# A change to a kernel

A Trainium2 kernel in raw Bass. Each change is traced through the code before it is run; then its result is given, and at the end why.

## The inputs

From the reference program:

~~~python
D_MODEL = 2048
BATCH = 1
SEQ = 256
DEPTH = 2
DEC_BATCH = 8
DEC_SEQ = 8
PAST_LEN = 2048
PAGE_SIZE = 128
N_META = 16
EPS = 1e-6
MLSTM_HEADS = 4
MLSTM_DV = D_MODEL // MLSTM_HEADS
MLSTM_DK = MLSTM_DV // 2
MLSTM_CHUNK = 64
QK_WIDTH = MLSTM_HEADS * MLSTM_DK
V_WIDTH = MLSTM_HEADS * MLSTM_DV
MLSTM_IN_WIDTH = 2 * QK_WIDTH + 2 * V_WIDTH + 2 * MLSTM_HEADS
POOL_WINDOWS = (2, 4, 8, 16)
POOL_GROUPS = len(POOL_WINDOWS)
POOL_GROUP_DIM = D_MODEL // POOL_GROUPS
POOL_PAD = max(POOL_WINDOWS) - 1
D_FF = (8 * D_MODEL // 3 + 127) // 128 * 128
CONV_WIDTH = 3
CONV_PAD = CONV_WIDTH - 1
N_MLSTM_LAYERS = (DEPTH + 1) // 2
N_POOL_LAYERS = DEPTH // 2
kernel_name = 'mlstm_pool_hybrid_decode_step'
~~~

The reference program's inputs, by name, type and shape:

~~~text
x_prompt: float32 [1, 256, 2048]
x_sample: float32 [8, 8, 2048]
state_mlstm_C: float32 [1, 8, 4, 256, 512]
state_mlstm_n: float32 [1, 8, 4, 256]
state_mlstm_m: float32 [1, 8, 4]
state_pool: float32 [1, 8, 15, 2048]
state_ffn_conv: float32 [2, 8, 2, 5504]
meta_tokens: float32 [16, 2048]
norm_mix: float32 [2, 2048]
norm_ffn: float32 [2, 2048]
norm_final: float32 [2048]
w_mlstm_in: float32 [1, 2048, 6152]
b_mlstm_gate: float32 [1, 8]
g_mlstm_out: float32 [1, 2048]
w_mlstm_out: float32 [1, 2048, 2048]
w_pool: float32 [1, 4, 512, 512]
pool_scale: float32 [1, 2048]
w_up: float32 [2, 2048, 11008]
conv_w: float32 [2, 3, 5504]
conv_b: float32 [2, 5504]
w_down: float32 [2, 5504, 2048]
~~~

## The kernel

This version passes the check below. Parts that the changes do not touch are left out, as marked.

~~~python
from contextlib import ExitStack
import concourse.bass as bass
from concourse import mybir
F32 = mybir.dt.float32
F32R = mybir.dt.float32r
ALU = mybir.AluOpType
ACT = mybir.ActivationFunctionType
P = 128
D = 2048
KT = D // P
META, SEQ = 16, 256
NP = META + SEQ
NB, NS = 8, 8
T = NP + NB * NS
# ... lines 15 to 19 left out
FT = F // P
TOK = [(0, 128), (128, 128), (256, T - 256)]
TL = TOK[2][1]
PADW = 15
CW = 512
WARM = 22
SLOTS = 4
TA = 3 * 128
TWIN = 2 * 128 + 32
STRIPS, PER = 4, 2
X0, X1, X2, XW = 0, NP, NP + NP - 128, NP + NP - 128 + 128
SPANS = [(0, P), (P - PADW, P), (2 * P - 2 * PADW, T - 2 * P + 2 * PADW)]
OUTS = [(META - 2, P), (P, 2 * P - PADW), (2 * P - PADW, T)]
# ... lines 33 to 39 stand in the diff
N_PASS = FT // PASS_T
TAIL_T = FT - N_PASS * PASS_T
C_PASS = 4 * (KT // 2) + 4 * (PASS_T // 2)
LAST_T = PASS_T + TAIL_T
C_LAST = 6 * (KT // 2) + 4 * ((LAST_T + 1) // 2)
C_POOL = C_FFN0 + (N_PASS - 1) * C_PASS + C_LAST
C_FFN1 = C_POOL + 4 * 2
HB = 2 * N_PASS + 1
ROWS = 2 * NB + 2
C_END = C_FFN1 + (N_PASS - 1) * C_PASS + C_LAST
E_HEAD = 12 + 16
# ... lines 51 to 66 left out
        self.eng, self.sem, self.base, self.n = eng, sem, 0, 0
# ... lines 68 to 79 left out
def program(nc, I, O):
    with ExitStack() as ctx:
        def sb(name, shape, dt=F32):
            return ctx.enter_context(nc.sbuf_tensor(name, shape, dt))
        def sem(name):
            return ctx.enter_context(nc.semaphore(name))
        bank = [ctx.enter_context(nc.psum_tensor(f"bank{i}", [P, 512], F32)) for i in range(8)]
        SA, SB = bank[0:4], bank[4:8]
# ... lines 88 to 90 left out
        xh = sb("xh", [P, KT, T], F32R)
        xl = sb("xl", [P, KT, T], F32R)
        w_raw = sb("w_raw", [P, SLOTS, 2, CW])
        w_hi = sb("w_hi", [P, SLOTS, 2, CW], F32R)
        w_lo = sb("w_lo", [P, SLOTS, 2, CW], F32R)
        hh = sb("hh", [P, LAST_T, T], F32R)
        hl = sb("hl", [P, LAST_T, T], F32R)
        ident = sb("ident", [P, P])
        ones = sb("ones", [P, P])
        mask = sb("mask", [P, XW])
        par = sb("par", [P, 7 * KT])
# ... lines 102 to 162 left out
        xtok = view(0, 3 * D).rearrange("p (s n) -> p s n", n=D)
# ... lines 164 to 168 left out
        spent = view(9318, D // 2)
# ... lines 170 to 182 left out
        XT = [view(at, D, n) for at, (_, n) in zip((0, 3392, 5440), SPANS)]
        psto = view(7668, D, SPANS[2][1])
        mend = view(2880, 4 * (OUTS[2][1] - OUTS[2][0])).rearrange("p (f t) -> p f t", f=4)
        band, mixer, at = [], [], 9716
        for (c0, c1), (_, n) in zip(OUTS, SPANS):
            for tables in (band, mixer):
                tables.append(view(at, 4 * (c1 - c0), n).rearrange("p (w n) -> p w n", w=4))
                at += 4 * (c1 - c0)
        past = view(at, 4 * (OUTS[2][1] - OUTS[2][0]), NB * PADW).rearrange("p (w n) -> p w n", w=4)
        pbuf = view(13000, D, NB * PADW)
        ytok = view(7668, 3 * D).rearrange("p (s n) -> p s n", n=D)
        nsto = view(5620, DK, NB * H)
        npst = view(5876, DK, H)
        sums = {k: view(14758 if k == 1 else 15670, T) for k in range(1, 5)}
        def seqs(ap, pad=0):
            return ap.rearrange("p (b s) -> p b s", s=NS + pad)[:, :, pad:]
        raw_landed = [sem(f"raw_landed{s}") for s in range(SLOTS)]
        hi_done, lo_done, chunk_used = sem("hi_done"), sem("lo_done"), sem("chunk_used")
# ... lines 201 to 209 stand in the diff
        st_sq, st_squ = sem("square_ready"), sem("square_used")
        xh_done, xl_done = sem("xh_done"), sem("xl_done")
        ssq_ready, rms_mm, rt_ready, r_ready = sem("ssq_ready"), sem("rms_mm"), sem("rt_ready"), sem("r_ready")
        wgg_ready, gates_mm = sem("wgg_ready"), sem("gates_mm")
        row_abs, row_exp, row_ln, rows_ready = sem("row_abs"), sem("row_exp"), sem("row_ln"), sem("rows_ready")
        gcol_mm, gcol_a, gcol_em = sem("gcol_mm"), sem("gcol_a"), sem("gcol_em")
        mrow_ready, mb_ready, mb_read = sem("mrow_ready"), sem("mb_ready"), sem("mb_read")
        x_exp, pm_ready, qm_ready = sem("x_exp"), sem("pm_ready"), sem("qm_ready")
        s_ready, kt_ready, ps_ready, ktok_ready = sem("s_ready"), sem("kt_ready"), sem("ps_ready"), sem("ktok_ready")
        sig_done, vt_ready, vtok_high, vtok_low = sem("sig_done"), sem("vt_ready"), sem("vtok_high"), sem("vtok_low")
# ... lines 220 to 252 left out
        def _(sp):
            def chunk(c, k, parts):
                s = k % SLOTS
                if not (isinstance(c, int) and c + k < SLOTS):
                    sp.wait_ge(lo_done, c + (k - SLOTS + 1))
                for to, src in parts:
                    sp.dma_start(to(w_raw[:, s]), src).then_inc(raw_landed[s], 16)
            def by_row(w, k0, c0, n=CW):
                return [(lambda r, j=j: r[:, j, 0:n], w[:, bass.ds(k0 + j, 1), bass.ds(c0, n)].rearrange("p a n -> p (a n)"))
                        for j in range(2)]
            def one_row(w, k0, c0):
                return [(lambda r, j=j: r[:, 0, j * 256:j * 256 + 256],
                         w[:, bass.ds(k0, 1), bass.ds(c0 + j * 256, 256)].rearrange("p a n -> p (a n)"))
                        for j in range(2)]
            def x_piece(p):
                cols = PIECES[p]
                for rows, s, src in ((slice(0, META), 0, I["meta_tokens"]), (slice(META, P), 0, I["x_prompt"][0, 0:P - META]),
                                     (slice(0, P), 1, I["x_prompt"][0, P - META:2 * P - META]),
                                     (slice(0, META), 2, I["x_prompt"][0, 2 * P - META:SEQ]),
                                     (slice(META, TL), 2, I["x_sample"].rearrange("b s d -> (b s) d"))):
                    sp.dma_start(xtok[rows, s, cols], src[:, cols]).then_inc(in_x[p], 16)
# ... lines 274 to 286 stand in the diff
            with nc.allow_non_contiguous_dma(reason="40 gate biases and stabilisers"):
                sp.dma_start(bg[0:H, :], I["b_mlstm_gate"][0, 0:H].rearrange("(h a) -> h a", a=1)).then_inc(in_gate, 16)
                sp.dma_start(bg[32:32 + H, :], I["b_mlstm_gate"][0, H:2 * H].rearrange("(h a) -> h a", a=1)).then_inc(in_gate, 16)
                sp.dma_start(row[11][0:H, 0:NB], I["state_mlstm_m"][0].rearrange("b h -> h b")).then_inc(in_gate, 16)
            sp.dma_start(mb[:, :, :].rearrange("p b h -> p (b h)"),
                         I["state_mlstm_m"].rearrange("a b h -> a (b h)").to_broadcast([P, NB * H])).then_inc(in_gate, 16)
            qk_chunk(0, 0, 6)
            for i in range(2):
                sp.dma_start(ctok[:, 2 * i, :], I["conv_w"][i, 0:2].rearrange("j (k p) -> (j k) p", p=P)).then_inc(in_tab, 16)
                sp.dma_start(ctok[0:FT, 2 * i + 1, :], I["conv_w"][i, 2].rearrange("(k p) -> k p", p=P)).then_inc(in_tab, 16)
                sp.dma_start(ctok[FT:2 * FT, 2 * i + 1, :],
                             I["conv_b"][i].rearrange("(k p) -> k p", p=P)).then_inc(in_tab, 16)
            sp.dma_start(ntok, I["state_mlstm_n"][0].rearrange("b h k -> (b h) k")).then_inc(in_tab, 16)
            qk_chunk(0, 0, 7)
# ... lines 301 to 309 left out
            def head(h, c):
                if not isinstance(h, int):
                    for k in range(KT // 2):
                        qk_chunk(c, h, k)
# ... lines 314 to 350 left out
            def down(i, c, j, kd):
                k0 = 0
                for n in range(4):
                    if n == 0 and i == 0 and kd > PASS_T:
# ... lines 355 to 357 left out
                        sp.dma_start(psto, I["norm_mix"][1:2, :].to_broadcast([SPANS[2][1], D])).then_inc(in_gain, 16)
# ... lines 359 to 394 left out
                    sp.dma_start(to[:, q * 512:(q + 1) * 512], ytok[0:n, s, q * 512:(q + 1) * 512]).then_inc(stored, 16)
            sp.wait_ge(stored, 16 * (2 + 2 + 12))
            for b in range(NB):
                sp.wait_ge(c_stored[b], H * 16)
            sp.wait_ge(cst_stored, 16 * H)
            sp.wait_ge(tail_stored[0], 2 * 32 * (N_PASS + 1))
            sp.wait_ge(tail_stored[1], 2 * 32 * N_PASS)
        @block.tensor
        def _(pe):
            def split_products(out, kt, s, j, m, xhk, xlk, first, last):
                wh, wl = w_hi[:, s, j, m:m + P], w_lo[:, s, j, m:m + P]
# ... lines 406 to 413 stand in the diff
                    pe.wait_ge(lo_done, c + (k0 + i + 1))
                    if fresh:
                        fresh(2 * i)
                    for t in range(nt):
                        if i == 0 and free:
                            free(t)
                        if i == 0 and guard and t in guard:
                            pe.wait_ge(*guard[t])
                        for j in range(min(2, nkt - 2 * i)):
                            kt = 2 * i + j
                            mm_ = split_products(banks[t][:, c0:T], kt, s, j, t * P, xhi[:, kt, c0:T], xlo[:, kt, c0:T],
                                                 kt == 0, kt == nkt - 1)
                        if i == (nkt + 1) // 2 - 1 and t < nt - 1:
                            mm_.then_inc(acc_done, 1)
                    mm_.then_inc(chunk_used, 1)
            def after(e):
                return lambda t: pe.wait_ge(evac, e + (t + 1))
            def turned(n):
                if n % 3 < 2:
                    pe.wait_ge(st_ev, 2 + 2 * (n // 3) + n % 3)
# ... lines 434 to 450 stand in the diff
                turned(11)
                pe.wait_ge(wgg_ready, 1)
                for k in range(KT // 4):
                    for s in range(4):
                        kt = 4 * k + s
                        m_ = pe.matmul(SB[3][32 * s:32 * s + 32, 0:T], wgg[:, kt, :], x[:, kt, :], start=(k == 0),
                                       stop=(k == KT // 4 - 1), skip_group_check=True)
                m_.then_inc(gates_mm, 1)
            def row_scales():
                pe.wait_ge(rdiag_ready, 1)
                for s, (t0, n) in enumerate(TOK):
                    m_ = pe.matmul(SB[0][:, t0:t0 + n], ones[0:n, :], rdiag[0:n, s, 0:n], start=True, stop=True)
# ... lines 463 to 465 left out
            def parameters():
                pe.wait_ge(in_tab, 16 * 7)
                for i in range(2):
                    for s in range(2):
                        at = (2 * i + s) * 2 * FT
                        m_ = pe.transpose(SB[2][:, at:at + 2 * FT], ctok[:, 2 * i + s, :], ident[0:2 * FT, 0:2 * FT])
                m_.then_inc(st_tr, 1)
                for k in range(2):
                    m_ = pe.transpose(SB[3][:, k * 32:(k + 1) * 32], ntok[:, k * P:(k + 1) * P], ident[0:32, 0:32])
                m_.then_inc(st_tr, 1)
            pe.wait_ge(consts, 1)
            for _ in range(WARM):
# ... lines 478 to 483 stand in the diff
                pe.matmul(out, ones[:, :], sums[k], start=True, stop=True).then_inc(rms_mm, 1)
            def new_states(h, e):
                def products(r):
                    i, k = r // 2, r % 2
                    if r == 0:
                        pe.wait_ge(evac, e)
                        pe.wait_ge(wkb_ready, h + 1)
                    else:
                        pe.wait_ge(c_updated, 16 * h + 4 * r)
                    ks = slice(k * P, (k + 1) * P)
                    for n, (wk, vt) in enumerate(((wkb_h, vtok_h), (wkb_h, vtok_l), (wkb_l, vtok_h))):
                        for s in range(STRIPS):
                            own = slice(32 * s, 32 * s + 32)
# ... lines 497 to 499 left out
                return {at: (lambda r=r: products(r)) for r, at in enumerate((1, 2, 4, 5))}
            def head(h, c, e):
                first = h == 0
                def columns():
                    pe.wait_ge(rows_ready, 1)
                    pe.wait_ge(evac, e + 4)
                    for s in range(3):
                        cols = slice(s * P, s * P + P) if s < 2 else slice(0, P)
                        at = s * 8
                        pe.transpose(SA[1][:, at:at + 4], row[8][0:H, cols] if s < 2 else rpad[0], ident[0:H, 0:H])
                        m_ = pe.transpose(SA[1][:, at + 4:at + 8], mtrow[:, cols] if s < 2 else rpad[1], ident[0:H, 0:H])
                    m_.then_inc(gcol_mm, 1)
                    stabilisers(SA[3])
                def stabilisers(out):
                    pe.wait_ge(mrow_ready, h + 1)
                    pe.matmul(out[:, 0:T], ones[32:32 + H, :], mm[:, :], start=True, stop=True).then_inc(mb_ready, 1)
                def next_stabilisers():
# ... lines 517 to 523 stand in the diff
                else:
                    gemm(SA, c, 0, KT, 4, xh, xl, 0, free=after(e - 8), amid={**new_states(h - 1, e), 7: next_stabilisers})
                    guard = {t: (c_updated, 16 * h) for t in range(3)}
                    guard[3] = (mb_read, h + 1)
                def scores():
                    if first:
                        pe.wait_ge(gcol_a, 1)
                        pe.wait_ge(mb_read, 1)
                    pe.wait_ge(evac, e + 4)
                    for s, (out, t0, t1) in enumerate(((SA[0][:, X0:X1], 0, NP), (SA[0][:, X1:X2], P, NP),
                                                       (SA[3][:, 0:P], 2 * P, TA))):
                        for k in range(2):
                            m_ = pe.matmul(out, qk[:, 2 + k, s * P:(s + 1) * P], qk[:, k, t0:t1],
                                           start=(k == 0), stop=(k == 1))
                    m_.then_inc(s_ready, 1)
                    for k in range(2):
                        for s in range(3):
                            m_ = pe.transpose(SA[1 + k][:, s * P:(s + 1) * P], qk[:, 2 + k, s * P:(s + 1) * P], ident[:, :])
                    m_.then_inc(kt_ready, 1)
                def values():
                    pe.wait_ge(evac, e + 8)
                    for f in range(4):
                        for s in range(3):
                            m_ = pe.transpose(SB[f][:, s * P:(s + 1) * P], v[:, f, s * P:(s + 1) * P], ident[:, :])
# ... lines 548 to 584 left out
                def hidden():
                    pe.wait_ge(n_read, h + 1)
                    pe.wait_ge(hn_ready, 3 * h + 3)
                    for s, (t0, n) in enumerate(((0, P), (P, P), (2 * P, P))):
                        for f in range(4):
                            m_ = pe.transpose(SB[f][:, t0:t0 + n], hn[:, s, f * P:(f + 1) * P], ident[:, :])
                    m_.then_inc(ht_ready, 1)
                gemm(SB, c, 8, KT, 4, xh, xl, 0, free=None if first else after(e - 4), guard=guard,
                     amid={2: columns, 5: scores} if first else {2: scores})
                gemm(SA, c, 16, KT, 4, xh, xl, 0,
                     guard={0: (ps_ready, h + 1), 1: (ktok_ready, h + 1)},
                     amid={1: values, 3: own_numerators, 4: past_numerators, 7: hidden})
                pe.wait_ge(wkp_ready, h + 1)
                for k in range(2):
                    pe.wait_ge(evac, e + (8 + (3, 4)[k]))
                    for s in range(2):
                        ks = slice(k * P, (k + 1) * P)
                        weighted(SA[2 + k][:, :], wkp_h[:, s, ks], wkp_l[:, s, ks], s, s == 0, False)
                for n, (wk, vt) in enumerate(((wkp_h, vtok_h), (wkp_h, vtok_l), (wkp_l, vtok_h))):
                    for k in range(2):
                        tail = slice(32 * k, 32 * k + META)
# ... lines 606 to 608 left out
                guard = {2: (cst_ready, 2 * h + 1), 3: (cst_ready, 2 * h + 2)}
                for n in range(4):
                    gemm((SA, SB)[n % 2], c, 24 + 2 * n, 4, 4, hh, hl, 0,
                         free=after(e + 4 + 4 * n) if n >= 2 else None, guard=guard if n == 0 else None,
                         fresh=(lambda kt: pe.wait_ge(hl_ready, 4 * h + (kt + 2))) if n == 0 else None)
            def up(i, c, e, j, nq, nt):
                first = j == 0
                fresh = (lambda kt: pe.wait_ge(xl_done, (1 + i) * KT + kt + 2)) if first else None
                eb = 0
                k0 = 0
                for q in range(nq):
                    hj = i * HB + 2 * j + q
                    def history():
# ... lines 622 to 626 left out
                        pe.transpose(SB[2][:, 0:n], hb[0:n, :], ident[0:n, 0:n]).then_inc(hist_mm, 1)
                    amid = {} if q else {4: history}
                    if first and q == 0 and i == 0:
                        amid = {**new_states(H - 1, e), 7: history}
                    gemm(SA, c, k0, KT, nt, xh, xl, G0[i],
                         free=after(e + (eb - 8)), fresh=fresh if q == 0 else None,
                         guard={2: (tail_read, hj)} if q == 1 or j == N_PASS else None, amid=amid)
# ... lines 634 to 637 left out
                    guard = {} if q else {2: (hist_read, hj + 1)}
                    if first and q == 0:
                        guard[3] = (rt_ready, (2, 4)[i])
                    gemm(SB, c, k0, KT, nt, xh, xl, A0[i], free=after(e + (eb - 4)), guard=guard,
                         amid={4: lambda: tails(q, nt, hj + 1)})
                    k0 += KT // 2
                    eb += 2 * nt
            def down(i, c, e, j, n_q, nt, hj, amid_last=None):
                k0 = 0
                for n in range(4):
                    if n == 0:
                        free = lambda t: pe.wait_ge(evac, e - nt)
                    elif n == 1:
                        free = lambda t: pe.wait_ge(evac, e)
                    else:
                        free = after(e + (4 * n - 8))
                    gemm((SA, SB)[n % 2], c, k0, n_q, 4, hh, hl, A0[i], free=free, guard={2: (tail_read, hj)} if n == 0 else None,
                         fresh=(lambda kt: pe.wait_ge(hl_ready, 4 * H + i * FT + 8 * j + min(kt + 2, n_q))) if n == 0 else None,
                         amid={1: amid_last} if n == 3 and amid_last else None)
                    k0 += (n_q + 1) // 2
            def tails(q, nt, n):
                pe.wait_ge(last_ready, n)
                pe.transpose(SA[2][0:nt * ROWS, 0:P], last[:, q, 0:nt * ROWS], ident[:, :]).then_inc(tail_mm, 1)
            def turn(i):
                n, (c0, m) = i // 3, SPANS[i % 3]
# ... lines 663 to 669 left out
                for t in range(4):
                    m_ = pe.transpose(turn_bank[i][0:m, t * P:(t + 1) * P], x[:, 4 * n + t, c0:c0 + m], ident[:, :])
# ... lines 672 to 675 left out
            def pooling():
# ... lines 677 to 681 left out
                for s, (c0, m) in enumerate(SPANS):
                    out, cols, one = SB[3][0:m, s:s + 1], slice(c0, c0 + m), ones[:, 0:1]
                    pe.matmul(out, squares[2][:, 2, cols], one, start=True, stop=False)
                    used = pe.matmul(out, squares[2][:, 3, cols], one, start=False, stop=False)
                    m_ = pe.matmul(out, sums[2][:, cols], one, start=False, stop=True)
# ... lines 687 to 690 left out
                def mix(g):
# ... lines 692 to 697 left out
                    for t in range(4):
# ... lines 699 to 704 left out
                        ks = slice(kt * P, (kt + 1) * P)
# ... lines 706 to 710 left out
                def project(g):
                    free = [lambda t: pe.wait_ge(xt_read[(7 + t) % 2], (7 + t) // 2 + 1), lambda t: pe.wait_ge(pd_low, 13 + t),
                            after(E_POOL), after(E_POOL + 4)][g]
                    gemm((SA, SB)[g % 2], C_POOL, 2 * g, 4, 4, xh[:, 4 * g:4 * g + 4], xl[:, 4 * g:4 * g + 4], G0[1],
                         free=free, fresh=lambda kt: pe.wait_ge(pd_low, 4 * g + kt + 2))
# ... lines 716 to 719 left out
            def normalisers():
                pe.wait_ge(evac, E_END - 4)
                for k in range(2):
                    m_ = pe.transpose(SA[0][0:NB * H, k * P:(k + 1) * P], nT[:, k].rearrange("p b h -> p (b h)"), ident[:, :])
                m_.then_inc(no_mm, 1)
                for k in range(2):
                    m_ = pe.transpose(SA[1][0:H, k * P:(k + 1) * P], nP[:, k], ident[:, :])
# ... lines 727 to 740 left out
            for q in range(4):
                if q == 2:
# ... lines 743 to 745 left out
                    for s in range(3):
                        n = NB * NS if s == 2 else P
                        out, cols, one = SB[3][0:n, s:s + 1], slice(META + s * P, META + s * P + n), ones[:, 0:1]
                        pe.matmul(out, squares[4][:, 2, cols], one, start=True, stop=False)
                        pe.matmul(out, squares[4][:, 3, cols], one, start=False, stop=False)
                        m_ = pe.matmul(out, sums[4][:, cols], one, start=False, stop=True)
                    m_.then_inc(rms_mm, 1)
                for t in range(4):
                    kt = 4 * q + t
                    pe.wait_ge(y_ready, kt + 1)
                    for s in range(3):
# ... lines 757 to 767 left out
                        m_ = pe.transpose(YB[i % 8][0:n, t * P:(t + 1) * P], x[:, kt, META + s * P:META + s * P + n], ident[:, :])
# ... lines 769 to 771 left out
        def _(act):
            def hi(c, k):
# ... lines 774 to 777 left out
                if not (isinstance(c, int) and c + k < SLOTS):
                    act.wait_ge(chunk_used, c + (k - SLOTS + 1))
                nc.scalar.activation(w_hi[:, s], w_raw[:, s], ACT.Copy).then_inc(hi_done, 1)
# ... lines 781 to 783 left out
            def turned(i):
# ... lines 785 to 789 left out
                nc.scalar.activation(XT[s][:, n * CW:(n + 1) * CW], turn_bank[i][0:SPANS[s][1], :], ACT.Copy).then_inc(xt_read[0], 1)
            def hand_over(stage, n):
# ... lines 792 to 794 left out
                for kt in range(4 * n, 4 * n + 4):
                    act.wait_ge(evac, e + kt + 1)
                    if stage in (1, 3):
                        c0 = G0[stage // 2]
                        nc.scalar.activation(xh[:, kt, c0:], x[:, kt, c0:], ACT.Copy,
                                             scale=par[:, gain + kt:gain + kt + 1]).then_inc(xh_done, 1)
# ... lines 801 to 804 left out
                for kt in range(4 * n, 4 * n + 4):
                    g = par[:, gain + kt:gain + kt + 1]
                    if stage == 4 and n < 3:
                        act.wait_ge(st_sq, sq + kt + 1)
                        nc.scalar.activation(x[:, kt, META:], x[:, kt, META:], ACT.Copy, scale=g).then_inc(y_ready, 1)
            def first_squares(k0, k1):
                for kt in range(k0, k1):
                    if kt > 3:
                        act.wait_ge(st_squ, kt - 3)
                    nc.scalar.activation(squares[1][:, kt % 4], x[:, kt], ACT.Square).then_inc(st_sq, 1)
            def rms(ps, k):
                act.wait_ge(rms_mm, k)
                nc.scalar.activation(sums[k], ps[:, 0:T], ACT.Sqrt, bias=eps[:, :], scale=1.0 / D).then_inc(rt_ready, 1)
# ... lines 818 to 835 stand in the diff
                    nc.scalar.activation(spent[0:n, 0:cols.stop - cols.start], xtok[0:n, s, cols], ACT.Square,
                                         accum_out=parts[0:n, s, p:p + 1]).then_inc(row_sq, 1)
            at = 0
            for a in (I["norm_mix"], I["norm_ffn"], I["norm_final"].rearrange("(a n) -> a n", a=1), I["g_mlstm_out"],
                      I["pool_scale"]):
                n = a.shape[0] * KT
# ... lines 842 to 847 stand in the diff
            hi(0, 2)
            gather(1)
            x_high(1)
            hi(0, 3)
            gather(2)
            x_high(2)
            hi(0, 4)
            act.wait_ge(consts, 2)
            row_squares(0)
            hi(0, 5)
            row_squares(1)
            gather(3)
# ... lines 860 to 863 left out
            nc.scalar.activation(rtok[:, 1], rtok[:, 0], ACT.Sqrt, bias=eps[:, :], scale=1.0 / D).then_inc(rt_ready, 1)
            act.wait_ge(gates_mm, 1)
            nc.scalar.activation(gsum, SB[3][:, 0:T], ACT.Copy).then_inc(gates_read, 1)
# ... lines 867 to 878 left out
            def head(h, c, e):
# ... lines 880 to 885 left out
                else:
                    his(c, 10, 12)
                    act.wait_ge(gcol_a, 1)
                    nc.scalar.activation(gcol[:, :, 1], gcol[:, :, 1], ACT.Exp, scale=-1.0).then_inc(gcol_em, 1)
# ... lines 890 to 895 left out
                for k in range(2):
                    m_ = nc.scalar.activation(ktok[:, :, k * P:(k + 1) * P],
                                              SA[1 + k][:, 0:TA].rearrange("p (s n) -> p s n", n=P), ACT.Copy)
# ... lines 899 to 901 left out
                nc.scalar.activation(PS_h, PS, ACT.Copy).then_inc(ps_high, 1)
                his(c, 16, 20)
                for f in range(4):
                    act.wait_ge(vt_ready, 4 * h + f + 1)
                    nc.scalar.activation(vtok_h[:, :, f * P:(f + 1) * P],
                                         SB[f][:, 0:TA].rearrange("p (s n) -> p s n", n=P), ACT.Copy).then_inc(vtok_high, 1)
# ... lines 908 to 916 left out
                nc.scalar.activation(stat[:, 5], stat[:, 4], ACT.Sqrt, bias=eps[:, :], scale=1.0 / DV).then_inc(z_sqrt, 1)
# ... lines 918 to 920 left out
                nc.scalar.activation(wkp_h[:, 0], ktok[:, 0], ACT.Copy, scale=X[:, X1 - 1:X1])
                nc.scalar.activation(wkp_h[:, 1], ktok[:, 1], ACT.Copy, scale=X[:, X2 - 1:X2])
                nc.scalar.activation(wkp_h[:, 2], ktok[:, 2], ACT.Copy, scale=wtail[:, :]).then_inc(wkp_high, 1)
# ... lines 924 to 927 left out
                for f in range(4):
                    act.wait_ge(hf_ready, 4 * h + f + 1)
                    nc.scalar.activation(hh[:, f], hf[:, f], ACT.Copy).then_inc(hh_ready, 1)
# ... lines 931 to 933 left out
                for k in range(2):
                    nc.scalar.activation(Cst[:, k], SA[2 + k][:, :], ACT.Copy).then_inc(cst_ready, 1)
                act.wait_ge(wsum_ready, 2 * h + 2)
                act.wait_ge(wkp_ready, h + 1)
                for i in range(PER):
                    m_ = nc.scalar.activation(wkb_h[:, i], ktok[:, 2], ACT.Copy, scale=wsum[:, 4 + i:5 + i])
# ... lines 940 to 948 left out
            def up(i, c, e, j, nq, nt, h0=0):
# ... lines 950 to 952 left out
                for q in range(nq):
# ... lines 954 to 964 left out
                    if q == 0:
                        act.wait_ge(hist_mm, i * (N_PASS + 1) + j + 1)
                        if nq > 1:
                            if not (i == 0 and first):
                                act.wait_ge(hist_read, hj)
                            nc.scalar.activation(hist, SB[2][:, nt * 2 * NB:nq * nt * 2 * NB], ACT.Copy).then_inc(hist_kept, 1)
# ... lines 971 to 978 left out
                    nc.scalar.activation(E[:, 0:nt, 2 + NP:].rearrange("p f (b s) -> p f b s", s=NS + 2)[:, :, :, 0:2],
                                         past.rearrange("p (f b s) -> p f b s", b=NB, s=2),
                                         ACT.Copy).then_inc(hist_read, 1)
# ... lines 982 to 984 left out
                    for t in range(nt):
                        act.wait_ge(evac, e + (eb + t + 1))
                        nc.scalar.activation(Tt[:, t, a0:GW - 2], E[:, t, a0 + 2:GW], ACT.Identity,
                                             bias=cp[:, 3, 4 * q + t:4 * q + t + 1],
                                             scale=cp[:, 2, 4 * q + t:4 * q + t + 1]).then_inc(tap0_ready, 1)
# ... lines 990 to 996 left out
                    for t in range(nt):
                        act.wait_ge(evac, e + (eb + nt + t + 1))
                        nc.scalar.activation(hh[:, h0 + 4 * q + t, a0:], fh[:, t, a0:], ACT.Copy).then_inc(hh_ready, 1)
# ... lines 1000 to 1004 left out
            def last_down(i, c, k0):
                nd = (LAST_T + 1) // 2
                for n in range(4):
# ... lines 1008 to 1020 left out
                    if i == 1 and n == 2:
                        act.wait_ge(no_mm, 2)
                        nc.scalar.activation(nsto, SA[0][0:NB * H, 0:DK], ACT.Copy).then_inc(no_read, 1)
                        nc.scalar.activation(npst, SA[1][0:H, 0:DK], ACT.Copy).then_inc(no_read, 1)
# ... lines 1025 to 1031 left out
            def tails(i, j, q, nt, n):
# ... lines 1033 to 1037 left out
                nc.scalar.activation(tst[0:nt * ROWS, q], SA[2][0:nt * ROWS, 0:P], ACT.Copy).then_inc(tail_read, 1)
                act.wait_ge(tail_read, n)
                cols = bass.ds((j * 8 + 4 * q) * P, nt * P)
                act.dma_start(O["conv_prompt"][i, 0][:, cols].rearrange("r (t p) -> r t p", p=P),
                              tst[0:2 * nt, q]).then_inc(tail_stored[q], 16)
                act.dma_start(O["conv_sample"][i].rearrange("b r f -> (b r) f")[:, cols].rearrange("r (t p) -> r t p", p=P),
                              tst[2 * nt:ROWS * nt, q]).then_inc(tail_stored[q], 16)
            def pooling():
# ... lines 1046 to 1048 left out
                nc.scalar.activation(stat[:, 5, 0:2], SB[3][:, 0:2], ACT.Sqrt, bias=eps[:, :], scale=1.0 / D)
                nc.scalar.activation(stat[0:n, 5, 2:3], SB[3][0:n, 2:3], ACT.Sqrt, bias=eps[0:n, :],
                                     scale=1.0 / D).then_inc(rt_ready, 1)
                act.wait_ge(r_ready, 3)
                act.wait_ge(tables_ready, 1)
                nc.scalar.activation(mixer[1], band[1], ACT.Copy, scale=stat[:, 6, 1:2]).then_inc(mixer_a, 1)
# ... lines 1055 to 1057 left out
                def past_end(kt):
                    act.wait_ge(mixed, kt + 1)
                    nc.scalar.activation(mend[:, kt % 4], SB[kt % 4][:, T:2 * T - a], ACT.Copy).then_inc(mend_past, 1)
                def high(g):
                    for t in range(4):
# ... lines 1063 to 1066 left out
                        nc.scalar.activation(xh[:, kt, G0[1]:a], SB[t][:, G0[1]:a], ACT.Copy, scale=par[:, KT + kt:KT + kt + 1])
                        nc.scalar.activation(xh[:, kt, a:], mend[:, t], ACT.Copy).then_inc(xh_done, 1)
# ... lines 1069 to 1087 left out
            nc.scalar.activation(stat[:, 5, 0:2], SB[3][:, 0:2], ACT.Sqrt, bias=eps[:, :], scale=1.0 / D).then_inc(rt_ready, 1)
            nc.scalar.activation(stat[0:64, 5, 2:3], SB[3][0:64, 2:3], ACT.Sqrt, bias=eps[0:64, :], scale=1.0 / D).then_inc(rt_ready, 1)
            act.wait_ge(pool_stored, 48)
            act.wait_ge(r_ready, 5)
            for i in range(0, 12, 2):
# ... lines 1093 to 1095 left out
                nc.scalar.activation(ytok[0:n, s, q * 512:(q + 1) * 512], YB[i % 8][0:n, :], ACT.Copy,
                                     scale=stat[0:n, 6, s:s + 1]).then_inc(y_read[0], 1)
        @block.vector
        def _(dve):
            step = Chain(dve, dve_step)
            V = nc.vector
            def lo(c, k):
                s = k % SLOTS
                if isinstance(c, int) and c + k >= C_END:
                    return
                dve.wait_ge(hi_done, c + (k + 1))
                V.tensor_tensor(w_lo[:, s], w_raw[:, s], w_hi[:, s].bitcast(F32), ALU.subtract).then_inc(lo_done, 1)
            def los(c, k0, k1):
                for k in range(k0, k1):
                    lo(c, k)
            def x_low(stage, gain, c0, k0, k1):
                for kt in range(k0, k1):
                    dve.wait_ge(xh_done, stage * KT + kt + 1)
                    V.scalar_tensor_tensor(xl[:, kt, c0:], x[:, kt, c0:], par[:, gain * KT + kt:gain * KT + kt + 1],
                                           xh[:, kt, c0:].bitcast(F32), ALU.mult, ALU.subtract).then_inc(xl_done, 1)
            def inv_rms(k):
                dve.wait_ge(rt_ready, k)
                V.reciprocal(rbc[:, :], sums[k - 1]).then_inc(r_ready, 1)
                dve.wait_ge(r_ready, k)
            def summed(t, nt, a, c):
                if t < nt - 1:
                    dve.wait_ge(acc_done, a + (t + 1))
                else:
                    dve.wait_ge(chunk_used, c)
            def add_to_x(banks, n, c0, a, c):
                for t in range(4):
# ... lines 1127 to 1145 stand in the diff
            x_low(0, 0, 0, 8, 12)
            lo(0, 4)
            lo(0, 5)
            dve.wait_ge(in_gate, 16 * 5)
            dve.wait_ge(consts, 2)
            dve.wait_ge(st_ev, 1)
            V.tensor_tensor(wgg[:, :, 0:8], wgr, par[:, 0:KT].unsqueeze(2).to_broadcast([P, KT, 8]), ALU.mult).then_inc(wgg_ready, 1)
            gather(3)
            x_low(0, 0, 0, 12, 16)
            dve.wait_ge(row_sq, 9)
            step(V.tensor_tensor(rtok[:, 2], parts[:, :, 0], parts[:, :, 1], ALU.add))
            V.tensor_tensor(rtok[:, 0], rtok[:, 2], parts[:, :, 2], ALU.add).then_inc(row_sum, 1)
            lo(0, 6)
            dve.wait_ge(rt_ready, 1)
            step(V.reciprocal(rtok[:, 2], rtok[:, 1]))
            for s in range(3):
                m_ = V.tensor_scalar(rdiag[:, s], ident[:, :], rtok[:, 2, s:s + 1], None, ALU.mult)
            m_.then_inc(rdiag_ready, 1)
            lo(0, 7)
# ... lines 1165 to 1168 left out
            h4 = slice(0, H)
# ... lines 1170 to 1173 left out
            lo(0, 8)
            dve.wait_ge(st_tr, 14)
            V.tensor_copy(cpar[:, :].rearrange("p i a f -> p (i a f)"), SB[2][:, 0:8 * FT]).then_inc(st_ev, 1)
            dve.wait_ge(st_tr, 15)
            V.tensor_copy(nT[:, :, :, :].rearrange("p k b h -> p (k b h)"), SB[3][:, 0:64]).then_inc(st_ev, 1)
            lo(0, 9)
# ... lines 1180 to 1193 left out
            def head(h, c, e, a):
# ... lines 1195 to 1217 left out
                lo(c, 11)
                if first:
                    dve.wait_ge(gcol_mm, 1)
                    V.tensor_copy(gcol[:, :].rearrange("p s a h -> p (s a h)"), SA[1][:, 0:24]).then_inc(gcol_a, 1)
                    lo(c, 12)
# ... lines 1223 to 1266 left out
                lo(c, 19)
                for f in range(4):
                    dve.wait_ge(vtok_high, 4 * h + f + 1)
                    cols = slice(f * P, (f + 1) * P)
                    V.tensor_tensor(vtok_l[:, :, cols], SB[f][:, 0:TA].rearrange("p (s n) -> p s n", n=P),
                                    vtok_h[:, :, cols].bitcast(F32), ALU.subtract).then_inc(vtok_low, 1)
# ... lines 1273 to 1280 left out
                lo(c, 23)
# ... lines 1282 to 1299 left out
                for s, scale in enumerate((X[:, X1 - 1:X1], X[:, X2 - 1:X2], wtail[:, :])):
                    m_ = V.scalar_tensor_tensor(wkp_l[:, s], ktok[:, s], scale, wkp_h[:, s].bitcast(F32), ALU.mult, ALU.subtract)
# ... lines 1302 to 1323 left out
                lo(c, 27)
                for n in range(4):
                    lo(c, 28 + 2 * n)
                    add_to_x((SA, SB)[n % 2], n, 0, a + (9 + 3 * n), c + (26 + 2 * n))
                    lo(c, 29 + 2 * n)
                    if isinstance(h, int) and h == H - 1:
                        x_low(1, 2, G0[0], 4 * n, 4 * n + 4)
            def scales(h, nM):
# ... lines 1332 to 1334 left out
                step(V.tensor_copy(gh[:, :], par[:, bass.ds(5 * KT + 4 * h, 4)]))
# ... lines 1336 to 1351 left out
            def up(i, c, e, j, nq, nt, a, h0=0):
# ... lines 1353 to 1356 left out
                for q in range(nq):
# ... lines 1358 to 1372 left out
                    lo(c, k0 + 11)
# ... lines 1374 to 1401 left out
            def down(i, c, a):
                nd = PASS_T // 2
                for n in range(4):
# ... lines 1405 to 1407 left out
                    lo(c, k0 + 3 + nd)
            def last_down(i, c, a):
                nd = (LAST_T + 1) // 2
                for n in range(4):
# ... lines 1412 to 1419 left out
                    if i == 1 and n == 3:
                        for kt in range(12, KT):
                            dve.wait_ge(st_sq, 3 * KT + kt + 1)
                            V.tensor_scalar(x[:, kt, META:], x[:, kt, META:], par[:, 4 * KT + kt:4 * KT + kt + 1], None,
                                            ALU.mult).then_inc(y_ready, 1)
                    if not (i == 0 and n == 3):
                        lo(c, k0 + 3 + nd)
# ... lines 1427 to 1440 left out
            def pooling():
                for i in (3, 5):
                    turned(i)
                lo(C_POOL, 2)
# ... lines 1445 to 1453 left out
                def end(kt):
                    t = kt % 4
                    dve.wait_ge(mend_past, kt + 1)
                    V.scalar_tensor_tensor(mend[:, t], SB[t][:, a:T], par[:, KT + kt:KT + kt + 1], mend[:, t],
                                           ALU.mult, ALU.add).then_inc(mend_ready, 1)
                def low(kt):
                    t = kt % 4
                    dve.wait_ge(xh_done, 2 * KT + kt + 1)
                    V.scalar_tensor_tensor(xl[:, kt, G0[1]:a], SB[t][:, G0[1]:a], par[:, KT + kt:KT + kt + 1],
                                           xh[:, kt, G0[1]:a].bitcast(F32), ALU.mult, ALU.subtract)
                    V.tensor_tensor(xl[:, kt, a:], mend[:, t], xh[:, kt, a:].bitcast(F32), ALU.subtract).then_inc(pd_low, 1)
# ... lines 1465 to 1468 left out
                def out(g):
                    for t in range(4):
                        summed(t, 4, A_POOL + 3 * g, C_POOL + 2 * g + 2)
                        f = 4 * g + t
                        V.scalar_tensor_tensor(x[:, f, G0[1]:], (SA, SB)[g % 2][t][:, G0[1]:T], par[:, 6 * KT + f:6 * KT + f + 1],
                                               x[:, f, G0[1]:], ALU.mult, ALU.add).then_inc(evac, 1)
                lo(C_POOL, 3)
# ... lines 1476 to 1480 left out
                for g in range(4):
                    lo(C_POOL, 4 + 2 * g)
                    out(g)
                    lo(C_POOL, 5 + 2 * g)
                    if g == 0:
                        rows()
                    if g < 3:
                        x_low(3, 3, G0[1], 4 * g, 4 * g + 4)
                x_low(3, 3, G0[1], 12, 16)
# ... lines 1490 to 1519 left out
        def _(pool):
# ... lines 1521 to 1523 left out
            step(G.memset(ident[:, :], 0.0))
            G.affine_select(out=ident[:, :], in_=ident[:, :], compare_op=ALU.not_equal, fill=1.0, base=0,
# ... lines 1526 to 1536 left out
            for s in range(4):
                own = slice(32 * s, 32 * s + 2 * H)
                G.tensor_copy(pick[own, 0:H], ident[own, 32 * s:32 * s + H])
                G.tensor_copy(pick[own, 32:32 + H], ident[own, 32 * s + H:32 * s + 2 * H])
# ... lines 1541 to 1612 left out
            def pool_tables():
                own = OUTS[2][1] - NP
                for i, w in enumerate(WINDOWS):
# ... lines 1616 to 1673 left out
OUTPUTS = [("y_prompt", (1, SEQ, D)), ("y_sample", (NB, NS, D)), ("C_prompt", (1, 1, H, DK, DV)), ("n_prompt", (1, 1, H, DK)),
           ("m_prompt", (1, 1, H)), ("pool_prompt", (1, 1, PADW, D)), ("conv_prompt", (2, 1, 2, F)),
           ("C_sample", (1, NB, H, DK, DV)), ("n_sample", (1, NB, H, DK)), ("m_sample", (1, NB, H)),
           ("pool_sample", (1, NB, PADW, D)), ("conv_sample", (2, NB, 2, F))]
# ... lines 1678 to 1682 left out
    arrays, I, O = {}, {}, {}
# ... lines 1684 to 1686 left out
        I[name] = nc.dram_tensor(f"in_{name}", a.shape, mybir.dt.from_np(a.dtype), kind="ExternalInput").ap()
# ... lines 1688 to 1692 left out
~~~

## The check

Each version is built for the chip and then run in the instruction-level simulator with its race detector on. The run must end, and the outputs must be finite and agree with the reference within bounds. A version can fail by a data race, a semaphore race, a deadlock, NaN or inf, wrong values, a read of memory that it has not written, or a refusal by the build. The simulator fills memory that was never written with NaN and refuses most reads of bytes that still belong to an earlier tile. The race detector takes semaphore waits and drains, with what follows from them, as order. Queue order serves between TensorE's matmuls and transposes, except in the row-tile case below; on another engine it does not order a compute instruction's write after an earlier compute instruction's read, whatever the distance. It also counts as data races, when nothing orders them, two engines on one PSUM bank and 32-partition quadrant, reads included; two matmuls from different row tiles of one tiling mode into one bank and quadrant; and two Pool instructions in which different Q7 cores both read or both write the same 16 partitions, the cores being counted from each operand's start partition. A wait on an engine's compute instruction covers its earlier compute instructions. Most reads of SBUF or PSUM bytes last written under another tensor's name are refused, padding included.

## Change 1, to the kernel above

~~~diff
--- before.py
+++ after.py
@@ -33,7 +33,8 @@
 WINDOWS = (2, 4, 8, 16)
 GW = 2 + NP + NB * (2 + NS)
 BIG = -1.0e38
-PIECES = (slice(0, D // 4), slice(D // 4, D // 2), slice(D // 2, D))
+HALF = 2 * P
+PIECES = (slice(0, HALF), slice(HALF, 2 * HALF), slice(D // 4, D // 2), slice(D // 2, 3 * D // 4), slice(3 * D // 4, D))
 C_HEAD = 3 * (KT // 2) + 4 * 2
 C_FFN0 = H * C_HEAD
 PASS_T = 8
@@ -201,9 +202,10 @@
         evac, acc_done = sem("accumulator_read"), sem("accumulator_done")
         dve_step, pool_step = sem("dve_step"), sem("pool_step")
         in_par, in_gate = sem("in_par"), sem("in_gate")
-        in_x = [sem(f"in_x{s}") for s in range(3)]
+        in_x = [sem(f"in_x{s}") for s in range(5)]
         consts, warmed = sem("consts"), sem("warmed")
         pe_passed, pool_passed = sem("pe_passed"), sem("pool_passed")
+        half_tr, half_ev, half_eva = sem("half_transposed"), sem("half_read_vector"), sem("half_read_scalar")
         st_tr, st_ev, st_eva = sem("start_transposed"), sem("start_read_vector"), sem("start_read_scalar")
         in_tab, row_sq, row_sum, rdiag_ready = sem("in_tables"), sem("rows_squared"), sem("rows_summed"), sem("rdiag_ready")
         rbc_mm, gates_read, gates_sum = sem("rbc_mm"), sem("gates_read"), sem("gates_sum")
@@ -274,13 +276,10 @@
             def qk_chunk(c, h, k):
                 chunk(c, k, [(lambda r, j=j: r[:, :, j * DK:(j + 1) * DK],
                               w_in[:, 2 * k:2 * k + 2, bass.ds(j * QK_W + h * DK, DK)]) for j in range(2)])
-            x_piece(0)
-            qk_chunk(0, 0, 0)
-            qk_chunk(0, 0, 1)
-            x_piece(1)
-            qk_chunk(0, 0, 2)
-            qk_chunk(0, 0, 3)
-            x_piece(2)
+            for p in range(4):
+                x_piece(p)
+                qk_chunk(0, 0, p)
+            x_piece(4)
             qk_chunk(0, 0, 4)
             qk_chunk(0, 0, 5)
             sp.dma_start(wgr, w_in[:, :, 2 * QK_W + 2 * V_W:]).then_inc(in_gate, 16)
@@ -406,8 +405,21 @@
                 pe.matmul(out, wh, xhk, start=first, stop=False)
                 pe.matmul(out, wh, xlk, start=False, stop=False)
                 return pe.matmul(out, wl, xhk, start=False, stop=last)
-            def gemm(banks, c, k0, nkt, nt, xhi, xlo, c0, free=None, guard=None, fresh=None, amid=None):
-                for i in range((nkt + 1) // 2):
+            def first_chunk(banks, c):
+                pe.wait_ge(lo_done, c + 1)
+                pe.wait_ge(xh_done, 2)
+                for t in range(4):
+                    for w in (w_hi, w_lo):
+                        for j in range(2):
+                            pe.matmul(banks[t][:, 0:T], w[:, 0, j, t * P:t * P + P], xh[:, j, :],
+                                      start=w is w_hi and j == 0, stop=False)
+                pe.wait_ge(xl_done, 2)
+                for t in range(4):
+                    for j in range(2):
+                        mm_ = pe.matmul(banks[t][:, 0:T], w_hi[:, 0, j, t * P:t * P + P], xl[:, j, :], start=False, stop=False)
+                mm_.then_inc(chunk_used, 1)
+            def gemm(banks, c, k0, nkt, nt, xhi, xlo, c0, free=None, guard=None, fresh=None, amid=None, done=0):
+                for i in range(done, (nkt + 1) // 2):
                     if amid and i in amid:
                         amid[i]()
                     s = (k0 + i) % SLOTS
@@ -434,17 +446,23 @@
                 else:
                     pe.wait_ge(st_eva, n // 3 + 1)
             def to_features(q):
-                pe.wait_ge(in_x[min(q, 2)], 16 * 5)
+                pe.wait_ge(in_x[q + 1], 16 * 5)
                 for s, (t0, m) in enumerate(TOK):
                     n = 3 * q + s
                     if n == 3:
                         pe.wait_ge(st_ev, 1)
                     elif n > 3:
                         turned(n - 4)
-                    for t in range(4):
+                    for t in range(2 if q == 0 else 0, 4):
                         kt = 4 * q + t
                         m_ = pe.transpose(SB[n % 4][:, t * P:t * P + m], xtok[0:m, s, kt * P:(kt + 1) * P], ident[0:m, 0:m])
                     m_.then_inc(st_tr, 1)
+            def first_half():
+                pe.wait_ge(in_x[0], 16 * 5)
+                for s, (t0, m) in enumerate(TOK):
+                    for t in range(2):
+                        m_ = pe.transpose(SB[s][:, t * P:t * P + m], xtok[0:m, s, t * P:(t + 1) * P], ident[0:m, 0:m])
+                    m_.then_inc(half_tr, 1)
             def gates():
                 turned(9)
                 turned(10)
@@ -478,6 +496,7 @@
                 pe.transpose(SA[0][:, 0:P], ident[:, :], ident[:, :])
             pe.wait_ge(in_par, 16 * 5)
             pe.transpose(SB[3][:, 0:7 * KT], ptok, ident[0:7 * KT, 0:7 * KT]).then_inc(st_tr, 1)
+            first_half()
             to_features(0)
             def sum_squares(out, k):
                 pe.wait_ge(ssq_ready, k)
@@ -517,7 +536,8 @@
                     pe.wait_ge(c_updated, 16 * h)
                     stabilisers(SB[3])
                 if first:
-                    gemm(SA, c, 0, KT, 4, xh, xl, 0, fresh=lambda kt: pe.wait_ge(xl_done, kt + 2),
+                    first_chunk(SA, c)
+                    gemm(SA, c, 0, KT, 4, xh, xl, 0, done=1, fresh=lambda kt: pe.wait_ge(xl_done, kt + 2),
                          amid={1: lambda: to_features(1), 2: lambda: to_features(2), 4: lambda: to_features(3), 5: gates,
                                6: row_scales, 7: parameters})
                     guard = {0: (r_ready, 1), 1: (row_abs, 1), 2: (st_ev, 10), 3: (st_ev, 11)}
@@ -818,18 +838,30 @@
             def sqrt_table():
                 nc.scalar.activation(warm[:, :], eps[:, :], ACT.Sqrt).then_inc(warmed, 1)
             def gather(q):
+                f = 2 if q == 0 else 0
                 act.wait_ge(st_tr, 1 + 3 * q + 3)
-                nc.scalar.activation(x[:, 4 * q:4 * q + 4, TOK[2][0]:T],
-                                     SB[(3 * q + 2) % 4][:, :].rearrange("p (f t) -> p f t", t=P)[:, :, 0:TL],
+                nc.scalar.activation(x[:, 4 * q + f:4 * q + 4, TOK[2][0]:T],
+                                     SB[(3 * q + 2) % 4][:, :].rearrange("p (f t) -> p f t", t=P)[:, f:, 0:TL],
                                      ACT.Copy).then_inc(st_eva, 1)
+            def gather_half():
+                act.wait_ge(half_tr, 3)
+                nc.scalar.activation(x[:, 0:2, TOK[2][0]:T], SB[2][:, 0:HALF].rearrange("p (f t) -> p f t", t=P)[:, :, 0:TL],
+                                     ACT.Copy).then_inc(half_eva, 1)
+            def x_high_half():
+                act.wait_ge(st_ev, 1)
+                act.wait_ge(half_ev, 2)
+                act.wait_ge(half_eva, 1)
+                for kt in range(2):
+                    nc.scalar.activation(xh[:, kt], x[:, kt], ACT.Copy, scale=par[:, kt:kt + 1]).then_inc(xh_done, 1)
             def x_high(q):
                 act.wait_ge(st_ev, 3 + 2 * q)
                 act.wait_ge(st_eva, q + 1)
-                for kt in range(4 * q, 4 * q + 4):
+                for kt in range(4 * q + (2 if q == 0 else 0), 4 * q + 4):
                     nc.scalar.activation(xh[:, kt], x[:, kt], ACT.Copy, scale=par[:, kt:kt + 1]).then_inc(xh_done, 1)
             def row_squares(p):
-                act.wait_ge(in_x[p], 16 * 5)
-                cols = PIECES[p]
+                cols = (slice(0, D // 4), slice(D // 4, D // 2), slice(D // 2, D))[p]
+                for q in ((0, 1), (2,), (3, 4))[p]:
+                    act.wait_ge(in_x[q], 16 * 5)
                 for s, (t0, n) in enumerate(TOK):
                     if p + s:
                         act.wait_ge(row_sq, 3 * p + s)
@@ -842,6 +874,8 @@
                 act.dma_start(ptok[at:at + n, :], a.rearrange("a (k p) -> (a k) p", p=P)).then_inc(in_par, 16)
                 at += n
             hi(0, 0)
+            gather_half()
+            x_high_half()
             gather(0)
             x_high(0)
             hi(0, 1)
@@ -1127,19 +1161,25 @@
                     summed(t, 4, a, c)
                     V.tensor_tensor(x[:, 4 * n + t, c0:], banks[t][:, c0:T], x[:, 4 * n + t, c0:], ALU.add).then_inc(evac, 1)
             def gather(q):
+                f = 2 if q == 0 else 0
                 for s in range(2):
                     dve.wait_ge(st_tr, 1 + 3 * q + s + 1)
-                    V.tensor_copy(x[:, 4 * q:4 * q + 4, s * P:s * P + P],
-                                  SB[(3 * q + s) % 4][:, :].rearrange("p (f t) -> p f t", t=P)).then_inc(st_ev, 1)
+                    V.tensor_copy(x[:, 4 * q + f:4 * q + 4, s * P:s * P + P],
+                                  SB[(3 * q + s) % 4][:, :].rearrange("p (f t) -> p f t", t=P)[:, f:]).then_inc(st_ev, 1)
+            def gather_half():
+                for s in range(2):
+                    dve.wait_ge(half_tr, s + 1)
+                    V.tensor_copy(x[:, 0:2, s * P:s * P + P],
+                                  SB[s][:, 0:HALF].rearrange("p (f t) -> p f t", t=P)).then_inc(half_ev, 1)
             dve.wait_ge(st_tr, 1)
             V.tensor_copy(par[:, :], SB[3][:, 0:7 * KT]).then_inc(st_ev, 1)
+            gather_half()
+            lo(0, 0)
             gather(0)
-            lo(0, 0)
-            x_low(0, 0, 0, 0, 2)
+            x_low(0, 0, 0, 0, 4)
             lo(0, 1)
-            x_low(0, 0, 0, 2, 4)
+            gather(1)
             lo(0, 2)
-            gather(1)
             x_low(0, 0, 0, 4, 8)
             gather(2)
             lo(0, 3)
~~~

### Trace

1. The diff, hunk by hunk.
- `HALF` = 256. `PIECES` becomes five column ranges of `xtok`: 0:256, 256:512, 512:1024, 1024:1536, 1536:2048.
- `in_x` grows to five semaphores; `half_tr`, `half_ev`, `half_eva` are new.
- Sync queue: `x_piece(p)` and `qk_chunk(0, 0, p)` alternate for p = 0..3, then `x_piece(4)`.
- TensorE: new `first_chunk` into `SA[0..3]`; `gemm` gains `done`.
- TensorE: `to_features(q)` gates on `in_x[q + 1]` and for q = 0 writes t = 2, 3 only; new `first_half` writes columns 0:256 of `SB[0..2]` and increments `half_tr`.
- TensorE order: `first_half()`, then `to_features(0)`.
- `head`, first: `first_chunk(SA, c)`, then `gemm(..., done=1)`.
- ScalarE: `gather(0)` and `x_high(0)` cover kt 2, 3; new `gather_half` reads `SB[2]`; new `x_high_half` writes `xh[:, 0:2]`; `row_squares` gates on several `in_x`.
- ScalarE order: `gather_half`, `x_high_half` before `gather(0)`.
- VectorE: new `gather_half` reads `SB[0]`, `SB[1]`; `gather`, `lo` and `x_low` are reordered.

2. Pieces against their readers. `x_piece` issues five DMAs on `in_x[p]`, so 80 is the full count of one piece.
- `first_half` reads columns 0:256 behind `in_x[0] >= 80`.
- `to_features(0)` reads kt 2, 3, columns 256:512, behind `in_x[1]`.
- q = 1: kt 4..7, columns 512:1024, `in_x[2]`. q = 2: 1024:1536, `in_x[3]`. q = 3: 1536:2048, `in_x[4]`.
- `row_squares` uses (0, 1) for 0:512, (2,) for 512:1024, (3, 4) for 1024:2048.
Every reader matches its piece.

3. Sync queue. Chunks k = 0..3 with c = 0 skip the `lo_done` gate, since `c + k < SLOTS`. The first gate is in chunk 4, `lo_done >= 1`, after `x_piece(4)` is issued. All pieces are therefore issued without depending on any compute.

4. Banks in `first_half` and `to_features(0)`, run by hand.
- `first_half`: s = 0 writes `SB[0][:, 0:128]` and `[:, 128:256]`, `half_tr` = 1. s = 1 writes the same columns of `SB[1]`, `half_tr` = 2. s = 2, m = 336 − 256 = 80, writes `SB[2][:, 0:80]` and `[:, 128:208]`, `half_tr` = 3.
- `to_features(0)`: n = 0, 1, 2 gives `SB[n % 4]` = `SB[0]`, `SB[1]`, `SB[2]`, with t = 2, 3, columns 256:512, all 128 partitions.
- Its gates: `pe.wait_ge(in_x[1], 80)`. `if n == 3` and `elif n > 3` do not fire for n = 0, 1, 2.

5. Readers of the first half. VectorE `gather_half` passes `dve.wait_ge(half_tr, 1)` and copies `SB[0][:, 0:HALF]`, then `half_tr >= 2` and `SB[1][:, 0:HALF]`. ScalarE `gather_half` passes `half_tr >= 3` and reads `SB[2][:, 0:HALF]`. Each read is ordered after its writes in `first_half`.

6. Question: is the VectorE read of `SB[0][:, 0:256]` ordered against the TensorE write of `SB[0][:, 256:512]` in `to_features(0)`?
- Read before write would need TensorE to gate on `half_ev` or on a signal that follows the read. The two calls are adjacent printed lines, and the only gate between them is `in_x[1]`, which only DMAs of the sync queue increment. By step 3 those DMAs depend on nothing from VectorE. `half_ev` and `half_eva` appear in gates only in `x_high_half`, on ScalarE.
- Write before read would need VectorE to gate on `st_tr >= 2` or on a signal that follows those transposes. Before `gather_half` it has `st_tr >= 1`, the `ptok` transpose into `SB[3]`, and `half_tr`, both incremented ahead of `to_features(0)` in TensorE order.
- The columns are disjoint, but the bank and all four quadrants are shared. The Trainium skill, page "PSUM — Partial Sum Buffer", states that a different address within one bank and quadrant still collides, and that guards go by bank and quadrant. The check counts two engines on one bank and quadrant as a data race.
No gate orders the pair in either direction: this is a PSUM bank conflict on `SB[0]`.

7. The same question for the other two banks. VectorE's read of `SB[1][:, 0:256]` (behind `half_tr >= 2`) meets the n = 1 transposes into `SB[1][:, 256:512]`. ScalarE's read of `SB[2]` (behind `half_tr >= 3`) meets the n = 2 transposes into `SB[2][:, 256:336]` and `[:, 384:464]`. Neither pair has a gate, so there are three unordered pairs.

8. Later reuse of these banks. n = 4 writes `SB[0]` after `turned(0)`, `st_ev >= 2`, VectorE's first copy in `gather(0)`, which covers its earlier `gather_half`. n = 6 writes `SB[2]` after `turned(2)`, `st_eva >= 1`, from ScalarE's `gather(0)`, which follows its `gather_half`. Both are ordered.

9. Writers of `x`, `xh`, `xl`.
- `x[:, 0:2, 0:256]` comes from VectorE `gather_half` (`half_ev` = 2), `x[:, 0:2, 256:336]` from ScalarE (`half_eva` = 1). The ScalarE view is [128, 2, 128] cut to `0:TL`, exactly the written columns.
- `x_high_half` gates on both, and on `st_ev >= 1` for `par`; `xh_done` reaches 2.
- `x_high(0)` gates on `st_ev >= 3` (par, two copies) and `st_eva >= 1`; `xh_done` reaches 4. The numbering kt + 1 that `x_low` uses is kept.
- `x_low(0, 0, 0, 0, 4)` reads `x[:, kt]` behind `xh_done >= kt + 1`, which carries those gates.

10. `first_chunk`. It gates on `lo_done >= 1`, which follows `hi_done >= 1` through `lo`, and on `xh_done >= 2`, later `xl_done >= 2`. Per bank t: `start=True` only for `w_hi`, j = 0; then three more `xh` products and two `xl` products without start. That is hi·xh, lo·xh, hi·xl for kt 0 and 1, the set in `split_products`. The four groups sit in four banks, so no start clears another group's bits. `gemm` resumes at i = 1, kt = 2, where `kt == 0` is false. `chunk_used` gets one increment here and seven in `gemm`, eight as before; `acc_done` increments only at i = 7. The operands have the dtypes of `split_products`.

11. Question: does the reorder close a cycle?
- TensorE: `first_half`, `to_features(0)` (`st_tr` = 4), `first_chunk`.
- VectorE: `gather_half`, `lo(0, 0)` needs `hi_done >= 1`, the first ScalarE step; `gather(0)` needs `st_tr` 2, 3; `x_low` 0..3 needs `xh_done` 4, which needs `st_ev` 3, already given. So `xl_done >= 2` is reached and chunk 0 ends.
- i = 1: `to_features(1)` needs `st_ev` 1, 2, 3 and `st_eva` 1. `lo(0, 1)` needs `hi(0, 1)`, which follows `x_high(0)`. `fresh(2)` needs `xl_done >= 4`. All are met.
- i = 2: `to_features(2)`, n = 6, 7, 8, needs `turned(2..4)`: `st_eva` 1, `st_ev` 4, 5, from `gather(1)`, which needs only `st_tr` 5, 6. `lo(0, 2)` needs `hi(0, 2)`, printed before ScalarE's `gather(1)`. `fresh(4)` needs `xl_done >= 6`, from `x_high(1)`, which needs `st_ev` 5 and `st_tr` 7.
- i = 3: `lo(0, 3)` follows `gather(2)`, whose `st_tr` 8, 9 were given at i = 2.
The printed chain advances. Lines 774 to 777 of `hi` are left out.

12. Growth: five more semaphores, and no new tensor. The total cannot be formed from the printed lines.

13. Weighing. Counts, writers, accumulation and progress hold in steps 2, 3 and 8 to 11. The fault of steps 6 and 7 is structural: the `gather_half` reads of `SB[0..2]` and the `to_features(0)` transposes into those banks have no order on any schedule, and they occur at the very start of the run. The forecast is that the build succeeds and the race detector reports a PSUM bank conflict, most likely first on `SB[0]` between TensorE and VectorE.

Verdict before the run: it fails with a data race (chance of passing: 4 in 100).

### Result

The version failed with a data race.

~~~text
PsumBankConflict: PSUM bank conflict (core 0): PE WRITE(bank4) and the earlier DVE READ(bank4) both use PSUM bank 4, partitions 0-31, and nothing orders them: the earlier instruction is DVE instruction #2 and engine PE is only synchronized with DVE instructions through #0.
Prior Instruction I-23954 : DVE TensorCopy wait:S[half_transposed]>=1 out=[dt.float32@x_set:[[5376, 128], [336, 2], [1, 128]]] in=[dt.float32@bank4_set:[[512, 128], [1, 256]]]  update:S[half_read_vector]++1
Current Instruction I-2853 :  PE Matmult wait:S[in_x1]>=80 out=[dt.float32@bank4_set+256:[[512, 128], [1, 128]]] in=[dt.float32@ident_set:[[128, 128], [1, 128]], dt.float32@area_set+256:[[16550, 128], [1, 128]]] start_tensor_calc=True stop_tensor_calc=True is_transpose=True tile_size=(128, 128) tile_position=(0, 0) 
~~~

## Trying a fix

Step 6 found it: bank4 is `SB[0]`; PE's `in_x1` >= 80 transpose at offset 256 meets DVE's read updating `half_read_vector`. A repair needs TensorE to wait for each first-half read: `half_ev` 1 and 2, `half_eva` 1, which also mends step 7's `SB[1]` and `SB[2]`.

~~~diff
--- before.py
+++ after.py
@@ -450,5 +450,9 @@
                 for s, (t0, m) in enumerate(TOK):
                     n = 3 * q + s
-                    if n == 3:
+                    if n < 2:
+                        pe.wait_ge(half_ev, n + 1)
+                    elif n == 2:
+                        pe.wait_ge(half_eva, 1)
+                    elif n == 3:
                         pe.wait_ge(st_ev, 1)
                     elif n > 3:
~~~

Each second-half write to `SB[0]`, `SB[1]` and `SB[2]` now follows the read of that bank's first half. The new waits close no cycle in the printed code: the two `gather_half` calls need only `st_tr` 1, `half_tr` and, on ScalarE, `hi(0, 0)`, all independent of `to_features(0)`. No count, bank or tensor changes. The remaining risk is a later fault in the reordered start or in left-out lines, and it looks small. Chance of passing: 88 in 100.

The patched version passed the check.

The pass confirms the added order: each second-half transpose group waits for its own bank's first-half read, so the patch cures the fault, though it was not run on a chip. It gives up the overlap of each read with the next transposes into that bank. The code shows another place to mend: first-half transposes and reads in `SA[0..2]`, where `first_chunk` already waits for `xh_done >= 2`. The added waits were not tested separately.

## Why change 1 failed

The deciding rule is that two engines may not use one PSUM bank and quadrant unordered, even at disjoint columns; it comes from the check and from the Trainium skill page "PSUM — Partial Sum Buffer". Before the change, `gather(0)` read each bank behind `st_tr`, after all four transposes into it. On a chip, the page says, accesses that overlap in time raise `PSUM_COLLISION` and colliding reads mostly return wrong data, so the harm is real and depends on timing (not run).

The trace in hindsight. Step 6 decided it, by finding no wait in either direction between the first-half read and the second-half write of one bank. One detail of step 11 is false: `to_features(1)` covers n = 3, 4, 5 and waits, beside `in_x[2]`, only for `st_ev` 1, 2 and 3, while `st_eva` 1 is first waited for by n = 6 in `to_features(2)`. The step's conclusion that the chain advances does not depend on it. For `SB[2]`, where m = 80, the full column ranges in steps 1, 4 and 5 are too wide: the accesses cover only 0:80 and 128:208 in the first half, and the writes only 256:336 and 384:464 in the second, as step 7 has it. The conflict does not depend on this either.

The pairs on `SB[1]` and `SB[2]` in step 7 are not reported in the message (not run as separate faults); the patched version orders both. Step 11 rested partly on the left-out lines of `hi`, and step 12 left the semaphore total open. The patched version keeps those lines and semaphores and adds only waits, so its pass settles both doubts for the build and the simulator.

To carry over. When a change splits the filling of a PSUM bank into two stages with a read by another engine in between, check that waits order the read and the second TensorE write, in either direction, or that the two use different banks or different quadrants. Disjoint columns within one bank and quadrant give no protection.
